# A change to a kernel

A Trainium2 kernel in raw Bass. Each change is traced through the code before it is run; then its result is given, and at the end why.

## The inputs

From the reference program:

~~~python
D_MODEL = 1024
BATCH = 1
SEQ = 1024
DEPTH = 1
N_META = 16
BLOCK = 128
META_PAD = BLOCK - N_META
CONV_CH = 256
CONV_K = 31
POOL_CH = 256
POOL_WINDOWS = (2, 4, 8, 16)
POOL_GROUPS = 4
POOL_GC = POOL_CH // POOL_GROUPS
POOL_OUT = D_MODEL // POOL_GROUPS
ATT_HEADS = 4
HEAD_DIM = 128
ATT_W = ATT_HEADS * HEAD_DIM
N_BRANCH = 3
D_IN = 2 * CONV_CH + POOL_CH + 3 * ATT_W + N_BRANCH * D_MODEL
D_FF = 3 * D_MODEL
FFN_K = 3
EPS = 1e-6
kernel_name = "hybrid_conv_pool_stickbreak_gated"
_drawn_inputs = setup_inputs
def setup_inputs(seed: int = 0) -> dict:
    key = jax.random.key(seed)
    ks = jax.random.split(key, 24)
    L = DEPTH
    return {
        "x": jax.random.normal(ks[0], (BATCH, SEQ, D_MODEL), jnp.float32),
        "meta": jax.random.normal(ks[1], (N_META, D_MODEL), jnp.float32),
        "norm1": 1.0 + 0.02 * jax.random.normal(ks[2], (L, D_MODEL), jnp.float32),
        "w_in": _w(ks[3], (L, D_MODEL, D_IN), D_MODEL),
        "conv_dw_w": _w(ks[4], (L, CONV_K, CONV_CH), CONV_K),
        "conv_dw_b": 0.02 * jax.random.normal(ks[5], (L, CONV_CH), jnp.float32),
        "conv_ln_g": 1.0 + 0.02 * jax.random.normal(ks[6], (L, CONV_CH), jnp.float32),
        "conv_ln_b": 0.02 * jax.random.normal(ks[7], (L, CONV_CH), jnp.float32),
        "w_conv_out": _w(ks[8], (L, CONV_CH, D_MODEL), CONV_CH),
        "b_conv_out": 0.02 * jax.random.normal(ks[9], (L, D_MODEL), jnp.float32),
        "w_pool_grp": _w(ks[10], (L, POOL_GROUPS, POOL_GC, POOL_OUT), POOL_GC),
        "pool_scale": 1.0 + 0.02 * jax.random.normal(ks[11], (L, D_MODEL), jnp.float32),
        "w_attn_out": _w(ks[12], (L, ATT_W, D_MODEL), ATT_W),
        "w_o": _w(ks[13], (L, D_MODEL, D_MODEL), D_MODEL),
        "norm2": 1.0 + 0.02 * jax.random.normal(ks[14], (L, D_MODEL), jnp.float32),
        "w_up": _w(ks[15], (L, D_MODEL, 2 * D_FF), D_MODEL),
        "ffn_dw_w": _w(ks[16], (L, FFN_K, 2 * D_FF), FFN_K),
        "ffn_dw_b": 0.02 * jax.random.normal(ks[17], (L, 2 * D_FF), jnp.float32),
        "w_down": _w(ks[18], (L, D_FF, D_MODEL), D_FF),
        "final_norm": 1.0 + 0.02 * jax.random.normal(ks[19], (D_MODEL,), jnp.float32),
    }
def setup_inputs(seed=0):
    import zlib
    import numpy as np
    out = dict(_drawn_inputs(seed))
    spreads = {}
    factors = {'norm1': 3.889,
     'conv_dw_b': 23.767,
     'conv_ln_g': 60.136,
     'conv_ln_b': 64.0,
     'b_conv_out': 46.184,
     'pool_scale': 6.392,
     'norm2': 13.122,
     'ffn_dw_b': 12.816,
     'final_norm': 8.053}
    for name, (base, spread) in spreads.items():
        noise = np.random.default_rng([zlib.crc32(name.encode()), seed]).standard_normal(out[name].shape)
        drawn = base * np.exp(spread * noise) if base else spread * noise
        out[name] = __import__('jax').numpy.asarray(drawn.astype(out[name].dtype))
    for name, factor in factors.items():
        out[name] = (out[name] * factor).astype(out[name].dtype)
    return out
~~~

## The kernel

This version passes the check below. Parts that the changes do not touch are left out, as marked.

~~~python
import concourse.bass as bass
from concourse import mybir
from contextlib import ExitStack
def hybrid_trunk_kernel(nc, x, meta, norm1, w_in, conv_dw_w, conv_dw_b, conv_ln_g, conv_ln_b, w_conv_out,
                        b_conv_out, w_pool_grp, pool_scale, w_attn_out, w_o, norm2, w_up, ffn_dw_w,
                        ffn_dw_b, w_down, final_norm, out):
    f32, f32r = mybir.dt.float32, mybir.dt.float32r
    ALU, ACT = mybir.AluOpType, mybir.ActivationFunctionType
    COPY = ACT.Copy
    P = 128
    SEQ, DM = x.shape[1], x.shape[2]
    NMETA = meta.shape[0]
    T = NMETA + SEQ
    KC = DM // P
    NT = -(-T // P)
    TP = NT * P
    REST = T - (NT - 1) * P
    TAPS, CONV = conv_dw_w.shape[1], conv_dw_w.shape[2]
    CC = CONV // P
    GRPS, GC, GOUT = w_pool_grp.shape[1:]
    POOLC = GRPS * GC
    WINDOWS = (2, 4, 8, 16)
    ATTW = w_attn_out.shape[1]
    DH = P
    HEADS = ATTW // DH
    FF = w_down.shape[1]
    FC = FF // P
    FTAPS = ffn_dw_w.shape[1]
    EPS = 1e-6
    SCALE = float(DH) ** -0.5
    COL_POOL = 2 * CONV
    COL_Q = COL_POOL + POOLC
    COL_K, COL_V, COL_GATE = COL_Q + ATTW, COL_Q + 2 * ATTW, COL_Q + 3 * ATTW
    THIRD = [(0, 352), (352, 344), (696, 344)]
    NU = len(THIRD)
    TW = THIRD[0][1]
    QW = T // 4
    TILES = [(i, n) for i in range(T // QW) for n in reversed(range((QW * (i + 1) - 2) // P + 1))]
    LAST = [n == 0 for _, n in TILES]
    FIRST = [k == 0 or TILES[k - 1][0] != TILES[k][0] for k in range(len(TILES))]
# ... lines 41 to 46 stand in the diff
    SPAN = [(0, 512), (512, 512), (1024, T - 1024)]
    C_N1, C_N2, C_BC, C_PS = 0, KC, 2 * KC, 3 * KC
    C_CB = 4 * KC
    C_LG, C_LB = C_CB + CC, C_CB + 2 * CC
    C_CW = C_CB + 3 * CC
    C_FW = C_CW + TAPS * CC
    C_FB = C_FW + FTAPS * 2 * FC
    NCOL = C_FB + 2 * FC
    SLOT_Q0 = 2 * CC
    SLOT_ATT = SLOT_Q0 + 3
    SLOT_MIX = SLOT_ATT + 3 * (HEADS - 1) + POOLC // P
    SLOT_OUT = SLOT_MIX + 4 * KC
    SLOT_FFN = SLOT_OUT + KC
    HALF_SLOTS = 6 + KC // 2
    SLOT_END = SLOT_FFN + 2 * FC + FC // 3 * (KC // 2)
    UNIT_Q0 = NU * SLOT_Q0
    UNIT_ATT = UNIT_Q0 + 3 * NU
    UNIT_MIX = UNIT_ATT + NU * HEADS + NU * (SLOT_MIX - SLOT_ATT)
    UNIT_OUT = UNIT_MIX + 2 * NU * 3 * KC
    UNIT_FFN = UNIT_OUT + NU * KC
    HALF_UP, HALF_DOWN = 6 * NU, NU * KC
    HALF_UNITS = HALF_UP + HALF_DOWN
    DVE_MIX = UNIT_MIX
    DVE_FFN = DVE_MIX + 3 * NU * KC
    ACT_OUT = 3 * NU * KC
    ACT_FFN = ACT_OUT + NU * KC
    def slot_att(h, j):
        return SLOT_ATT + 3 * h + j
    def unit_att(h):
        return UNIT_ATT + (4 * NU) * h
    def slot_left(n):
        if n < SLOT_Q0:
            return 2 * NU * (n // 2 + 1) - 1 + n % 2
        if n < SLOT_ATT:
            return UNIT_Q0 + NU * (n - SLOT_Q0 + 1)
        if n < SLOT_MIX:
            h = min((n - SLOT_ATT) // 3, HEADS - 1)
            return unit_att(h) + NU + NU * (n - slot_att(h, 0) + 1)
        if n < SLOT_OUT:
            c, j = divmod(n - SLOT_MIX, 4)
# ... lines 87 to 93 left out
    def fill_bound(h, idx):
        return KC * fillers(h) * min(idx, FILL_STEPS) // FILL_STEPS
    def fill_ended(h, idx):
        return range(fill_bound(h, idx - 1) // KC, fill_bound(h, idx) // KC) if idx >= 1 else range(0)
    def split_pieces(t, lag, parts):
        due = []
        for h in range(HEADS):
            for idx in range(NS):
                for f in fill_ended(h, idx):
                    piece = t - (h * NS + idx + lag)
# ... lines 104 to 108 left out
    with ctx:
        base = [-(-nc.sbuf_base // 32) * 32]
        def place(name, shape, dtype, at):
            return nc.alloc_sbuf_tensor_at(name, shape, dtype, offset=at)
        def take(name, shape, dtype=f32):
# ... lines 114 to 116 left out
            at = base[0]
            base[0] += -(-n // 32) * 32
# ... lines 119 to 130 left out
        HN = base[0]
        hn_hi = take("hn_hi", [P, KC, T], f32r)
        hn_lo = take("hn_lo", [P, KC, T], f32r)
        ATT = base[0]
        att_hi = take("att_hi", [P, HEADS, T], f32r)
        att_lo = take("att_lo", [P, HEADS, T], f32r)
        R = base[0]
# ... lines 138 to 150 left out
        R_TMP = R_V + 2 * UP
        W = -(-QW * B // 32) * 32
        zs = [place(f"zs{s}", [P, QW], f32, R_TMP + s * W) for s in range(3)]
        soft = [place(f"soft{s}", [P, QW], f32, R_TMP + (3 + s) * W) for s in range(2)]
        sp = place("sp", [P, QW], f32, R_TMP + 5 * W)
        sp_hi = [place(f"sp_hi{s}", [P, QW], f32r, R_TMP + (6 + s) * W) for s in range(2)]
        sp_lo = [place(f"sp_lo{s}", [P, QW], f32r, R_TMP + (8 + s) * W) for s in range(2)]
        att_w = [place(f"att_w{s}", [P, QW], f32, R_TMP + (10 + s) * W) for s in range(2)]
        a_hi = [place(f"a_hi{s}", [P, QW], f32r, R_TMP + (12 + s) * W) for s in range(2)]
        a_lo = [place(f"a_lo{s}", [P, QW], f32r, R_TMP + (14 + s) * W) for s in range(2)]
# ... lines 161 to 200 left out
        g_lo = place("g_lo", [P, RING, T], f32r, R + 14 * U)
        sq_out = [place(f"sq_out{s}", [P, DM], f32, HN + s * DM * B) for s in range(2)]
        y_out = [place(f"y_out{s}", [P, DM], f32, HN + (2 + s) * DM * B) for s in range(3)]
        psum = ctx.enter_context(nc.psum_tensor("psum", [P, 8, 512], f32))
        PZ, PU, PO = [3, 4], [5, 6], 7
        def sem(name):
            return ctx.enter_context(nc.semaphore(name))
        x_in = [sem(f"x_in{g}") for g in range(3)]
        params_in = sem("params_in")
        raw_in = [sem("raw_in0"), sem("raw_in1")]
        pool_w_in = sem("pool_w_in")
        x_again_in = sem("x_again_in")
        final_g_in = sem("final_g_in")
        stored = [sem(f"stored{s}") for s in range(3)]
        ident_set = sem("ident_set")
        masks32_set = sem("masks32_set")
        masks_set = sem("masks_set")
        cols_t = sem("cols_t")
        cols_set = sem("cols_set")
        glu_pad_set = sem("glu_pad_set")
        kv_pads_set = sem("kv_pads_set")
        pool_pad_set = sem("pool_pad_set")
        up_pads_set = sem("up_pads_set")
        pool_w_zeroed = sem("pool_w_zeroed")
        cnt_set = sem("cnt_set")
        x_ss = sem("x_ss")
        x_ms = sem("x_ms")
        x_std = sem("x_std")
        x_rstd = sem("x_rstd")
        xn_done = sem("xn_done")
        xt_done = sem("xt_done")
        hn_hi_done = sem("hn_hi_done")
        hn_done = sem("hn_done")
        w_hi_done = sem("w_hi_done")
        w_lo_done = sem("w_lo_done")
        unit_done = sem("unit_done")
        act_freed = sem("act_freed")
        dve_freed = sem("dve_freed")
        evac_hi = sem("evac_hi")
        sig_done = sem("sig_done")
# ... lines 241 to 257 stand in the diff
        o_hi_done = sem("o_hi_done")
        o_evac = sem("o_evac")
        mu_done = sem("mu_done")
        xc_done = sem("xc_done")
        sqc_done = sem("sqc_done")
        var_done = sem("var_done")
        stdc_done = sem("stdc_done")
        rstdc_done = sem("rstdc_done")
        yc_done = sem("yc_done")
        silu_done = sem("silu_done")
        s_hi_done = sem("s_hi_done")
        s_ready = sem("s_ready")
        win_chain = sem("win_chain")
        pooled_ready = sem("pooled_ready")
        mix_chain = sem("mix_chain")
        mix_done = sem("mix_done")
        mix_hi_done = sem("mix_hi_done")
        mix_split = sem("mix_split")
        h2_copied = sem("h2_copied")
        xt2_done = sem("xt2_done")
        res_done = sem("res_done")
        sqh_done = sem("sqh_done")
        ssum_done = sem("ssum_done")
        ss2_done = sem("ss2_done")
        std2_done = sem("std2_done")
        rstd2_done = sem("rstd2_done")
        scaled_done = sem("scaled_done")
        hn2_hi_done = sem("hn2_hi_done")
        hn2_done = sem("hn2_done")
        up_evac = sem("up_evac")
        tap_chain = sem("tap_chain")
        conv_done = sem("conv_done")
        gelu_done = sem("gelu_done")
        prod_done = sem("prod_done")
        g_hi_done = sem("g_hi_done")
        g_done = sem("g_done")
        ht_done = sem("ht_done")
        sso_done = sem("sso_done")
        mso_done = sem("mso_done")
# ... lines 297 to 383 left out
                    load_half(it * (2 * HALF_SLOTS) + (SLOT_FFN + 2 + half * HALF_SLOTS), it * 6 + 3 * half, 3)
            it = FC // 6 - 1
            for half in range(2):
                load_half(it * (2 * HALF_SLOTS) + (SLOT_FFN + 2 + half * HALF_SLOTS), it * 6 + 3 * half, 3 - half)
            for i in range(SEQ // P):
                e.wait_ge(y_done, i + 1)
                e.dma_start(out[0, i * P:(i + 1) * P, :], y_out[i % 3][:, :]).then_inc(stored[i % 3], 16)
            for s in range(3):
                e.wait_ge(stored[s], 16 * len(range(s, SEQ // P, 3)))
        @block.gpsimd
        def _(e):
            def split_lo(n):
                s = n % 2
                e.wait_ge(w_hi_done, n + 1)
                e.tensor_tensor(wl[s][:, :, :], raw[s][:, :, :], wh[s][:, :, :].bitcast(f32), ALU.subtract)\
                    .then_inc(w_lo_done, 1)
            def split_lo_at(s, n, tiles=KC):
                e.wait_ge(w_hi_done, n + 1)
                e.tensor_tensor(wl[s][:, 0:tiles, :], raw[s][:, 0:tiles, :], wh[s][:, 0:tiles, :].bitcast(f32),
                                ALU.subtract).then_inc(w_lo_done, 1)
            e.memset(ident[:, :], 0.0).then_inc(ident_set, 1)
            e.memset(ones[:, :], 1.0).then_inc(ident_set, 1)
            e.memset(eps[:, :], EPS).then_inc(ident_set, 1)
            e.wait_ge(ident_set, 3)
            e.affine_select(out=ident[:, :], in_=ident[:, :], compare_op=ALU.not_equal, fill=1.0, base=0,
                            pattern=[[-1, P]], channel_multiplier=1).then_inc(ident_set, 1)
            e.memset(mask32[:, :, :], -1.0).then_inc(masks32_set, 1)
            e.wait_ge(masks32_set, 1)
            e.affine_select(out=mask32[:, 0, :], in_=mask32[:, 0, :], compare_op=ALU.is_ge, fill=0.0, base=0,
                            pattern=[[-1, P]], channel_multiplier=1).then_inc(masks32_set, 1)
            e.affine_select(out=mask32[:, 1, :], in_=mask32[:, 1, :], compare_op=ALU.is_gt, fill=0.0, base=0,
                            pattern=[[1, P]], channel_multiplier=-1).then_inc(masks32_set, 1)
            e.memset(glu[:, :, 0:TAPS - 1], 0.0).then_inc(glu_pad_set, 1)
            e.iota(inv_cnt[:, :, :], pattern=[[0, CC], [1, LEFT]], base=1, channel_multiplier=0,
                   allow_small_or_imprecise_dtypes=True).then_inc(cnt_set, 1)
            split_lo(0)
            split_lo(1)
            e.wait_ge(xt_done, KC * len(GROUPS))
            for s in range(2):
# ... lines 423 to 440 stand in the diff
                    s, (k0, k1) = n % 2, PIECES[piece]
                    e.wait_ge(w_hi_done, n + 1)
                    ins = e.tensor_tensor(wl[s][:, k0:k1, :], raw[s][:, k0:k1, :], wh[s][:, k0:k1, :].bitcast(f32),
# ... lines 444 to 461 stand in the diff
                    e.tensor_tensor(a_lo[t % 2][:, :], att_w[t % 2][:, :], a_hi[t % 2][:, :].bitcast(f32),
                                    ALU.subtract).then_inc(a_split, 1)
                    lo_pieces(t)
            for t in range(STEPS, STEPS + 5):
                lo_pieces(t)
            e.wait_ge(o_evac, HEADS * (T // QW))
            e.memset(pool_w[:, :, :], 0.0).then_inc(pool_w_zeroed, 1)
            with e.Fori(0, KC) as c:
                n = SLOT_MIX + c * 4
                split_lo_at(0, n + 2)
                split_lo_at(1, n + 3, HEADS + CC + 1)
                split_lo_at(0, n + 4)
                split_lo_at(1, n + 5)
            for m in range(KC):
                split_lo(SLOT_OUT + 2 + m)
            split_lo(SLOT_FFN + 2)
            split_lo(SLOT_FFN + 3)
            def split_half(n, chunks, tail=0):
                for i in range(2 * chunks - 2):
                    split_lo_at(i % 2, n + i)
                for m in range(KC // 2):
                    split_lo_at(m % 2, n + (2 * chunks - 2 + m), 6)
                for i in range(2 - tail):
                    split_lo_at(i % 2, n + (2 * chunks - 2 + KC // 2 + i))
            with e.Fori(0, FC // 6 - 1) as it:
                for half in range(2):
                    split_half(it * (2 * HALF_SLOTS) + (SLOT_FFN + 4 + half * HALF_SLOTS), 3)
            n = SLOT_FFN + 4 + (FC // 6 - 1) * 2 * HALF_SLOTS
            split_half(n, 3)
            split_half(n + HALF_SLOTS, 2, tail=2)
        @block.scalar
        def _(e):
            raw_count = [0, 0]
            def split_hi(n, tiles=KC, dmas=1):
                s = n % 2
                raw_count[s] += 16 * dmas
                e.wait_ge(raw_in[s], raw_count[s])
                if n >= 2:
                    e.wait_ge(unit_done, slot_left(n - 2))
                e.activation(wh[s][:, 0:tiles, :], raw[s][:, 0:tiles, :], COPY).then_inc(w_hi_done, 1)
            def split_hi_at(s, left, raw_value, tiles=KC):
                e.wait_ge(raw_in[s], raw_value)
                e.wait_ge(unit_done, left)
                e.activation(wh[s][:, 0:tiles, :], raw[s][:, 0:tiles, :], COPY).then_inc(w_hi_done, 1)
# ... lines 506 to 519 left out
            def hn_hi_group(g):
                c0, cn = SPAN[g]
                for k in range(KC):
                    n = g * KC + k
                    if n == 0:
                        e.wait_ge(cols_set, 1)
                    e.wait_ge(xt_done, n + 1)
                    e.activation(hn_hi[:, k, c0:c0 + cn], psum[:, 3 + n % 4, 0:cn], COPY,
                                 scale=cols[:, C_N1 + k:C_N1 + k + 1]).then_inc(hn_hi_done, 1)
            def token_stats(g):
                i0, ni = GROUPS[g]
                e.wait_ge(x_in[g], (48, 16, 16)[g])
                for i in range(i0, i0 + ni):
                    r = P if i < NT - 1 else REST
                    if i >= 2:
                        e.wait_ge(x_ss, i - 1)
                    e.activation(junk[i % 2][0:r, :], xn[0:r, i, :], ACT.Square, accum_out=stat[0:r, i:i + 1])\
                        .then_inc(x_ss, 1)
                r = P if i0 < NT - 1 else REST
                e.wait_ge(x_ms, g + 1)
                e.activation(stat[0:r, NT + i0:NT + i0 + ni], stat[0:r, NT + i0:NT + i0 + ni], ACT.Sqrt)\
                    .then_inc(x_std, 1)
            token_stats(0)
            split_hi(0)
            split_hi(1)
            for g in range(3):
                if g < 2:
                    token_stats(g + 1)
                hn_hi_group(g)
            for c in range(CC):
                for tt, (t0, tw) in enumerate(THIRD):
                    n = NU * c + tt
                    e.wait_ge(unit_done, 2 * n + 2)
                    if n >= 2:
                        e.wait_ge(dve_freed, 2 * (n - 1))
                    e.activation(sig[n % 2][:, 0:tw], psum[:, unit_bank(2 * n + 1), 0:tw], ACT.Sigmoid)\
                        .then_inc(sig_done, 1)
                split_hi(2 * c + 2)
                split_hi(2 * c + 3)
            def qk_hi(u, dst, tt, scale):
                t0, tw = THIRD[tt]
# ... lines 561 to 580 stand in the diff
                        qk_hi(UNIT_Q0 + NU * j + tt, k_hi[0], tt, 1.0)
                split_hi(SLOT_Q0 + j + 2)
            e.preload_act_table_set("natural_log_exp_and_others")
            for tt in range(NU):
# ... lines 585 to 592 stand in the diff
                e.wait_ge(unit_done, u + 1)
                e.activation(v_hi[:, i0:i0 + ni, :],
                             psum[:, unit_bank(u), 0:ni * P].rearrange("p (n d) -> p n d", d=DH), COPY)\
                    .then_inc(evac_hi, 1)
            def hi_pieces(t):
                for n, piece in split_pieces(t, 0, 2):
                    s, half = n % 2, KC // 2
                    if piece == 0:
                        raw_count[s] += 16
                        e.wait_ge(raw_in[s], raw_count[s])
                        e.wait_ge(unit_done, slot_left(n - 2))
                    ks = slice(piece * half, (piece + 1) * half)
                    ins = e.activation(wh[s][:, ks, :], raw[s][:, ks, :], COPY)
                    if piece == 1:
                        ins.then_inc(w_hi_done, 1)
            v_hi_group(0, 0)
            v_hi_group(0, 1)
            split_hi(SLOT_Q0 + 4)
# ... lines 611 to 622 stand in the diff
                        hh, i = (t - 1) // NS, TILES[(t - 1) % NS][0]
                        e.wait_ge(o_mm, t)
                        e.activation(att_hi[:, hh, QW * i:QW * (i + 1)], psum[:, PO, 0:QW], COPY)\
                            .then_inc(o_hi_done, 1)
                    for f in fill_ended(h, idx):
                        if h < HEADS - 1 and f >= NU:
                            qk_hi(unit_att(h) + NU + f, (k_hi, q_hi)[f // NU - 1][(h + 1) % 2], f % NU,
                                  (1.0, SCALE)[f // NU - 1])
                    if h < HEADS - 1 and idx >= NS - 2:
                        v_hi_group(h + 1, idx - (NS - 2))
                    hi_pieces(t)
            e.wait_ge(o_mm, STEPS)
            e.activation(att_hi[:, HEADS - 1, T - QW:T], psum[:, PO, 0:QW], COPY).then_inc(o_hi_done, 1)
            RAW_MIX = list(raw_count)
            def gate_evac(c, j):
                t0, tw = THIRD[j % NU]
                u = c * (6 * NU) + (UNIT_MIX + j)
                e.wait_ge(unit_done, u + 1)
                e.activation(gate[:, j // NU, t0:t0 + tw], psum[:, unit_bank(j), 0:tw], ACT.Sigmoid)\
                    .then_inc(act_freed, 1)
            def splits_mix(c, which):
                left = c * (6 * NU) + (UNIT_MIX + (NU * (which + 1) if which < 3 else 6 * NU))
                if which == 0:
                    split_hi_at(0, left, c * 32 + (RAW_MIX[0] + 16))
                if which == 1:
                    e.wait_ge(raw_in[1], c * 48 + (RAW_MIX[1] + 32))
                    e.wait_ge(unit_done, left)
                    e.activation(wh[1][:, 0:HEADS + CC, :], raw[1][:, 0:HEADS + CC, :], COPY)
                    e.activation(raw[1][:, HEADS + CC, :], pool_w[:, bass.ds(c, 1), :].rearrange("p a n -> p (a n)"),
                                 COPY)
                    e.activation(wh[1][:, HEADS + CC, :], pool_w[:, bass.ds(c, 1), :].rearrange("p a n -> p (a n)"),
                                 COPY).then_inc(w_hi_done, 1)
                if which == 2:
                    split_hi_at(0, left, c * 32 + (RAW_MIX[0] + 32))
                if which == 3:
                    split_hi_at(1, left, c * 48 + (RAW_MIX[1] + 48))
            def load_branch_tiles(c):
                e.wait_ge(w_lo_done, c * 4 + (SLOT_MIX + 2))
                for k, kn, w in ((0, HEADS, w_attn_out), (HEADS, CC, w_conv_out)):
                    e.dma_start(raw[1][:, k:k + kn, :],
# ... lines 663 to 671 left out
            for tt, (t0, tw) in enumerate(THIRD):
                e.wait_ge(var_done, tt + 1)
                e.activation(std_cv[:, t0:t0 + tw], psum[:, (PU[1], PO, PZ[0])[tt], 0:tw], ACT.Sqrt,
                             scale=1.0 / CONV, bias=eps[:, :]).then_inc(stdc_done, 1)
# ... lines 676 to 684 left out
            for cc in range(CC):
                e.activation(cv[:, cc, :], cv[:, cc, :], ACT.Silu, scale=cols[:, C_LG + cc:C_LG + cc + 1],
                             bias=cols[:, C_LB + cc:C_LB + cc + 1]).then_inc(silu_done, 1)
            for cc in range(CC):
                e.wait_ge(silu_done, cc + 1)
                e.activation(s_hi[:, cc, :], cv[:, cc, :], COPY).then_inc(s_hi_done, 1)
# ... lines 691 to 700 left out
            for tt, (t0, tw) in enumerate(THIRD):
                e.wait_ge(mix_done, NU * (KC - 1) + tt + 1)
                for k in range(0, KC, KC // 2):
                    e.activation(mix_hi[:, k:k + KC // 2, t0:t0 + tw], mixed[:, k:k + KC // 2, t0:t0 + tw], COPY)\
# ... lines 705 to 708 left out
            def h2_copy(i, m, tt):
# ... lines 710 to 713 left out
                e.activation(h2[:, m, t0:t0 + tw], psum[:, unit_bank(i), 0:tw], COPY).then_inc(act_freed, 1)
# ... lines 715 to 734 left out
            for q, (c0, cn) in enumerate(SPAN):
                e.wait_ge(ss2_done, q + 1)
                e.activation(rstd2[:, c0:c0 + cn], psum[:, PZ[0] + q, 0:cn], ACT.Sqrt, scale=1.0 / DM,
                             bias=eps[:, :]).then_inc(std2_done, 1)
                for k in range(KC):
                    n = q * KC + k
                    e.wait_ge(scaled_done, n + 1)
                    e.activation(hn_hi[:, k, c0:c0 + cn], scaled[n % 2][:, 0:cn], COPY,
                                 scale=cols[:, C_N2 + k:C_N2 + k + 1]).then_inc(hn2_hi_done, 1)
            RAW_FFN = list(raw_count)
            def up_tile(ch, e6, which, u):
# ... lines 746 to 754 left out
                for tt, (t0, tw) in enumerate(THIRD):
                    e.wait_ge(unit_done, u + (tt + 1))
                    bank = psum[:, NU * which + tt, 0:tw]
                    e.activation(up[which][:, FTAPS - 1 + t0:FTAPS - 1 + t0 + tw], bank, COPY)
                    last = e.activation(dst[:, t0:t0 + tw], bank, ACT.Identity, scale=w2, bias=bb)
                    last.then_inc(act_freed, 1)
            def gelu_and_hi(ch, e6):
# ... lines 762 to 765 left out
                e.activation(g_hi[:, e6 % RING, :], acc[2 * (e6 % 2) + 1][:, :], COPY).then_inc(g_hi_done, 1)
# ... lines 767 to 807 left out
        def _(e):
# ... lines 809 to 841 left out
                n = NU * c + tt
                e.wait_ge(sig_done, n + 1)
                e.tensor_tensor(glu[:, c, TAPS - 1 + t0:TAPS - 1 + t0 + tw], psum[:, unit_bank(2 * n), 0:tw],
                                sig[n % 2][:, 0:tw], ALU.mult).then_inc(dve_freed, 2)
            def conv_tap(i):
                c, tap, half = i // (2 * TAPS), i // 2 % TAPS, i % 2
                ts = slice(half * T // 2, (half + 1) * T // 2)
                w = cols[:, C_CW + tap * CC + c:C_CW + tap * CC + c + 1]
                src = glu[:, c, tap + half * T // 2:tap + (half + 1) * T // 2]
                if tap == 0:
                    e.wait_ge(dve_freed, 2 * NU * (c + 1))
                    if c == 0:
                        e.wait_ge(glu_pad_set, 1)
                    e.tensor_scalar(cv[:, c, ts], src, w, cols[:, C_CB + c:C_CB + c + 1], ALU.mult, ALU.add)\
                        .then_inc(conv_chain, 1)
                else:
                    e.wait_ge(conv_chain, i - 1)
                    e.scalar_tensor_tensor(out=cv[:, c, ts], in0=src, scalar=w, in1=cv[:, c, ts],
                                           op0=ALU.mult, op1=ALU.add).then_inc(conv_chain, 1)
            taps = [0]
            def conv_taps(n):
                until = min(taps[0] + n, 2 * TAPS * CC)
                for i in range(taps[0], until):
                    conv_tap(i)
                taps[0] = until
            for tt in range(NU):
                glu_third(0, tt)
            for c in range(1, CC):
                for tt in range(NU):
                    conv_taps(10)
                    glu_third(c, tt)
            hi_seen = [0]
            def qk_lo(u, dst, hi, tt, scale):
                t0, tw = THIRD[tt]
                hi_seen[0] += 1
                e.wait_ge(evac_hi, hi_seen[0])
                e.scalar_tensor_tensor(out=dst[:, t0:t0 + tw], in0=psum[:, unit_bank(u), 0:tw], scalar=scale,
                                       in1=hi[:, t0:t0 + tw].bitcast(f32), op0=ALU.mult, op1=ALU.subtract)\
                    .then_inc(dve_freed, 1)
# ... lines 881 to 887 stand in the diff
                    e.wait_ge(sp_split, t)
                e.scalar_tensor_tensor(out=sp[:, :], in0=zs[t % 3][:, :], scalar=0.0, in1=soft[t % 2][:, :],
# ... lines 890 to 898 stand in the diff
                    .then_inc(sp_split, 1)
            for j in range(3):
                for tt, (t0, tw) in enumerate(THIRD):
                    u = UNIT_Q0 + NU * j + tt
                    if j == 0:
                        copy_unit(u, vt[:, t0:t0 + tw])
                    else:
                        qk_lo(u, (k_lo, q_lo)[j - 1][0], (k_hi, q_hi)[j - 1][0], tt, (1.0, SCALE)[j - 1])
                    if j < 2 or tt == 0:
                        conv_taps(5)
            softplus(0)
            softplus_split(0)
            def v_lo_group(h, g):
                u = unit_att(h) + g
                i0, ni = VGROUPS[g]
                hi_seen[0] += 1
                e.wait_ge(evac_hi, hi_seen[0])
                e.tensor_tensor(v_lo[:, i0:i0 + ni, :],
                                psum[:, unit_bank(u), 0:ni * P].rearrange("p (n d) -> p n d", d=DH),
                                v_hi[:, i0:i0 + ni, :].bitcast(f32), ALU.subtract).then_inc(dve_freed, 1)
            v_lo_group(0, 0)
            v_lo_group(0, 1)
# ... lines 921 to 933 stand in the diff
                        if h == HEADS - 1:
                            copy_unit(u, pool_in[:, f // NU, LEFT + t0:LEFT + t0 + tw])
                        elif f < NU:
                            copy_unit(u, vt[:, t0:t0 + tw])
# ... lines 938 to 950 stand in the diff
                    if idx == 1:
                        v_lo_group(h, 2)
                    if t >= 1 and LAST[(t - 1) % NS]:
                        hh, i = (t - 1) // NS, TILES[(t - 1) % NS][0]
                        n_o = hh * (T // QW) + i
                        e.wait_ge(o_hi_done, n_o + 1)
                        e.tensor_tensor(att_lo[:, hh, QW * i:QW * (i + 1)], psum[:, PO, 0:QW],
                                        att_hi[:, hh, QW * i:QW * (i + 1)].bitcast(f32), ALU.subtract)\
# ... lines 959 to 964 stand in the diff
                            att_hi[:, HEADS - 1, T - QW:T].bitcast(f32), ALU.subtract).then_inc(o_evac, 1)
            for tt, (t0, tw) in enumerate(THIRD):
                e.wait_ge(mu_done, tt + 1)
                for cc in range(CC):
                    e.scalar_tensor_tensor(out=cv[:, cc, t0:t0 + tw], in0=psum[:, (PZ[0], PZ[1], PU[0])[tt], 0:tw],
                                           scalar=-1.0 / CONV, in1=cv[:, cc, t0:t0 + tw],
                                           op0=ALU.mult, op1=ALU.add).then_inc(xc_done, 1)
            chained = [0]
            def link(ins):
                ins.then_inc(win_chain, 1)
                chained[0] += 1
                e.wait_ge(win_chain, chained[0])
            link(e.memset(win[0][:, 0:LEFT], 0.0))
            link(e.memset(win[1][:, 0:LEFT], 0.0))
            e.wait_ge(cnt_set, 1)
            for g in range(GRPS):
                part = inv_cnt[GC * (g % 2):GC * (g % 2) + GC, g // 2, :]
                link(e.tensor_scalar(part, part, float(WINDOWS[g]), None, ALU.min))
            link(e.reciprocal(inv_cnt[:, :, :], inv_cnt[:, :, :]))
            e.wait_ge(pool_pad_set, 1)
            for c in range(CC):
                lo_w, hi_w = WINDOWS[2 * c], WINDOWS[2 * c + 1]
                cur, w_ = pool_in[:, c, :], 1
                flip = 0
                while w_ < lo_w:
                    dst = win[flip]
                    link(e.tensor_tensor(dst[:, LEFT:LEFT + T], cur[:, LEFT:LEFT + T], cur[:, LEFT - w_:LEFT - w_ + T],
                                         ALU.add))
                    cur, flip, w_ = dst, 1 - flip, 2 * w_
                dst = win[flip]
                link(e.tensor_tensor(dst[GC:P, LEFT:LEFT + T], cur[GC:P, LEFT:LEFT + T],
                                     cur[GC:P, LEFT - w_:LEFT - w_ + T], ALU.add))
                link(e.tensor_copy(dst[0:GC, LEFT:LEFT + T], cur[0:GC, LEFT:LEFT + T]))
                link(e.tensor_tensor(dst[:, LEFT:2 * LEFT], dst[:, LEFT:2 * LEFT], inv_cnt[:, c, :], ALU.mult))
                link(e.tensor_tensor(dst[:, LEFT:2 * LEFT], dst[:, LEFT:2 * LEFT], pool_in[:, c, LEFT:2 * LEFT],
                                     ALU.subtract))
                link(e.scalar_tensor_tensor(out=dst[:, 2 * LEFT:LEFT + T], in0=dst[:, 2 * LEFT:LEFT + T],
                                            scalar=inv_cnt[:, c, LEFT - 1:LEFT], in1=pool_in[:, c, 2 * LEFT:LEFT + T],
                                            op0=ALU.mult, op1=ALU.subtract))
                link(e.tensor_copy(pooled_hi[:, c, :], dst[:, LEFT:LEFT + T]))
# ... lines 1005 to 1041 left out
            for tt, (t0, tw) in enumerate(THIRD):
                for b_, k in enumerate(range(0, KC, KC // 2)):
                    e.wait_ge(mix_hi_done, 2 * tt + b_ + 1)
# ... lines 1045 to 1047 left out
            for m in range(KC):
                for g, (c0, cn) in enumerate(SPAN):
# ... lines 1050 to 1052 left out
                    e.tensor_tensor(h2[:, m, c0:c0 + cn], h2[:, m, c0:c0 + cn], psum[:, PZ[0] + n % 5, 0:cn], ALU.add)\
# ... lines 1054 to 1161 left out
        def _(e):
# ... lines 1163 to 1215 left out
            def scores(t):
                h, (i, n) = t // NS, TILES[t % NS]
                p_ = h % 2
                if t >= 2:
                    e.wait_ge(z_copied, t - 1)
                if t % NS == 0:
                    e.wait_ge(dve_freed, UNIT_Q0 + 2 * NU + 1 if h == 0 else unit_att(h))
                    e.wait_ge(kv_pads_set, 5)
                ks, qs = slice(n * P, (n + 1) * P), slice(i * QW, (i + 1) * QW)
                passes(psum[:, PZ[t % 2], 0:QW], (k_hi[p_][:, ks], k_lo[p_][:, ks]), (q_hi[p_][:, qs], q_lo[p_][:, qs]),
                       True, True).then_inc(z_done, 1)
            def weigh(t):
                i, n = TILES[t % NS]
                e.wait_ge(a_split, t + 1)
                if FIRST[t % NS]:
                    n_o = (t // NS) * (T // QW) + i
                    if n_o >= 1:
                        e.wait_ge(o_evac, n_o)
                if t % NS == 0:
                    e.wait_ge(dve_freed, unit_att(t // NS) + NU)
                passes(psum[:, PO, 0:QW], (v_hi[:, n, :], v_lo[:, n, :]), (a_hi[t % 2][:, :], a_lo[t % 2][:, :]),
                       FIRST[t % NS], LAST[t % NS]).then_inc(o_mm, 1)
# ... lines 1238 to 1245 left out
            def filler(h, idx):
                for n in range(fill_bound(h, idx), fill_bound(h, idx + 1)):
# ... lines 1248 to 1264 left out
            for h in range(HEADS):
                for idx in range(NS):
                    t = h * NS + idx
                    bank = psum[:, PU[(HEADS * h + TILES[idx][0]) % 2], 0:QW]
                    e.wait_ge(sp_split, t + 1)
                    e.matmul(bank, neg_tri[:, :], sp_hi[t % 2][:, :], start=FIRST[idx], stop=False,
# ... lines 1271 to 1273 left out
                    if t + 2 < STEPS:
                        scores(t + 2)
                    filler(h, idx)
                    if not LAST[idx]:
# ... lines 1278 to 1284 left out
                    if idx == 0:
                        v_transposes(h, 2)
                    if h < HEADS - 1 and idx in (NS - 3, NS - 2):
                        v_transposes(h + 1, idx - (NS - 3))
            weigh(STEPS - 1)
# ... lines 1290 to 1324 left out
            for tt, (t0, tw) in enumerate(THIRD):
                for cc in range(CC):
                    last = e.matmul(psum[:, (PZ[0], PZ[1], PU[0])[tt], 0:tw], ones[:, :], cv[:, cc, t0:t0 + tw],
                                    start=cc == 0, stop=cc == CC - 1)
                last.then_inc(mu_done, 1)
            for tt, (t0, tw) in enumerate(THIRD):
                gate_unit(0, 0, tt)
                e.wait_ge(sqc_done, tt + 1)
                if tt == 1:
                    e.wait_ge(o_evac, HEADS * (T // QW))
                for cc in range(CC):
                    last = e.matmul(psum[:, (PU[1], PO, PZ[0])[tt], 0:tw], ones[:, :], sq_cv[:, cc, 0:tw],
# ... lines 1337 to 1349 left out
            def out_unit(i, m, tt):
                n = SLOT_OUT + m
                if i < 2 * NU:
                    for b_ in range(2):
                        e.wait_ge(mix_split, 2 * tt + b_ + 1)
# ... lines 1355 to 1361 left out
            def x_transposes(m):
                for g, (i0, ni) in enumerate(GROUPS):
# ... lines 1364 to 1366 left out
                    for i in range(i0, i0 + ni):
                        if i < NT - 1:
                            last = e.transpose(psum[:, PZ[0] + n % 5, (i - i0) * P:(i - i0 + 1) * P],
                                               x_again[:, i, m * P:(m + 1) * P], ident[:, :])
                        else:
                            last = e.transpose(psum[:, PZ[0] + n % 5, 0:REST], x_last[0:REST, m * P:(m + 1) * P],
# ... lines 1373 to 1387 left out
            for q, (c0, cn) in enumerate(SPAN):
                e.wait_ge(ssum_done, KC - 2 + q + 1)
                e.wait_ge(res_done, NU * KC)
                e.matmul(psum[:, PZ[0] + q, 0:cn], ones[:, :], sq_sum[:, c0:c0 + cn], start=True, stop=True)\
# ... lines 1392 to 1465 left out
~~~

## The check

Each version is built for the chip and then run in the instruction-level simulator with its race detector on. The run must end, and the outputs must be finite and agree with the reference within bounds. A version can fail by a data race, a semaphore race, a deadlock, NaN or inf, wrong values, a read of memory that it has not written, or a refusal by the build. The simulator fills memory that was never written with NaN and refuses most reads of bytes that still belong to an earlier tile. The race detector takes semaphore waits and drains, with what follows from them, as order. Queue order serves between TensorE's matmuls and transposes, except in the row-tile case below; on another engine it does not order a compute instruction's write after an earlier compute instruction's read, whatever the distance. It also counts as data races, when nothing orders them, two engines on one PSUM bank and 32-partition quadrant, reads included; two matmuls from different row tiles of one tiling mode into one bank and quadrant; and two Pool instructions in which different Q7 cores both read or both write the same 16 partitions, the cores being counted from each operand's start partition. A wait on an engine's compute instruction covers its earlier compute instructions. Most reads of SBUF or PSUM bytes last written under another tensor's name are refused, padding included.

## Change 1, to the kernel above

~~~diff
--- before.py
+++ after.py
@@ -41,6 +41,7 @@
     MASKED = [P * n + P - 1 >= QW * i for i, n in TILES]
     NS = len(TILES)
     STEPS = NS * HEADS
+    MASKED_Z = -1e30
     FILL_STEPS = NS - 3
     VGROUPS = [(i, 3) for i in reversed(range(0, NT, 3))]
     GROUPS = [(0, 4), (4, 4), (8, 1)]
@@ -241,17 +242,16 @@
         conv_chain = sem("conv_chain")
         z_done = sem("z_done")
         z_copied = sem("z_copied")
-        nabs_done = sem("nabs_done")
+        z_masked = sem("z_masked")
+        abs_done = sem("abs_done")
         exp_done = sem("exp_done")
         log_done = sem("log_done")
         sp_done = sem("sp_done")
-        sp_masked = sem("sp_masked")
         sp_hi_done = sem("sp_hi_done")
         sp_split = sem("sp_split")
         u_done = sem("u_done")
         logit_done = sem("logit_done")
         a_done = sem("a_done")
-        a_masked = sem("a_masked")
         a_hi_done = sem("a_hi_done")
         a_split = sem("a_split")
         o_mm = sem("o_mm")
@@ -423,18 +423,15 @@
                 e.memset(k_hi[s][:, T:TP].bitcast(f32), 0.0).then_inc(kv_pads_set, 1)
                 e.memset(k_lo[s][:, T:TP].bitcast(f32), 0.0).then_inc(kv_pads_set, 1)
             e.memset(vt[:, T:TP], 0.0).then_inc(kv_pads_set, 1)
-            for n in range(2, SLOT_ATT + 2):
+            for n in range(2, SLOT_ATT + 1):
                 split_lo(n)
-            masked_sp = [0]
-            masked_a = [0]
-            def causal(buf, t):
+            def mask_z(t):
                 i, n = TILES[t % NS]
-                return e.affine_select(out=buf[:, :], in_=buf[:, :], compare_op=ALU.is_gt, fill=0.0,
-                                       base=QW * i - P * n, pattern=[[1, QW]], channel_multiplier=-1)
-            def mask_sp(t):
                 if MASKED[t % NS]:
-                    e.wait_ge(sp_done, t + 1)
-                    causal(sp, t).then_inc(sp_masked, 1)
+                    e.wait_ge(z_copied, t + 1)
+                    e.affine_select(out=zs[t % 3][:, :], in_=zs[t % 3][:, :], compare_op=ALU.is_gt, fill=MASKED_Z,
+                                    base=QW * i - P * n, pattern=[[1, QW]], channel_multiplier=-1)\
+                        .then_inc(z_masked, 1)
             PIECES = ((0, 3), (3, 6), (6, KC))
             def lo_pieces(t):
                 for n, piece in split_pieces(t, 2, len(PIECES)):
@@ -444,18 +441,17 @@
                                           ALU.subtract)
                     if piece == len(PIECES) - 1:
                         ins.then_inc(w_lo_done, 1)
-            mask_sp(0)
+            mask_z(0)
+            mask_z(1)
+            split_lo(SLOT_ATT + 1)
             for h in range(HEADS):
                 if h == HEADS - 1:
                     e.wait_ge(conv_chain, 2 * TAPS * CC)
                     e.memset(pool_in[:, :, 0:LEFT], 0.0).then_inc(pool_pad_set, 1)
                 for idx in range(NS):
                     t = h * NS + idx
-                    if t + 1 < STEPS:
-                        mask_sp(t + 1)
-                    if MASKED[idx]:
-                        e.wait_ge(a_done, t + 1)
-                        causal(att_w[t % 2], t).then_inc(a_masked, 1)
+                    if t + 2 < STEPS:
+                        mask_z(t + 2)
                     e.wait_ge(a_hi_done, t + 1)
                     if t >= 2:
                         e.wait_ge(o_mm, t - 1)
@@ -561,20 +557,25 @@
                 e.wait_ge(unit_done, u + 1)
                 e.activation(dst[:, t0:t0 + tw], psum[:, unit_bank(u), 0:tw], COPY, scale=scale)\
                     .then_inc(evac_hi, 1)
+            seen_masks = [0]
+            def log_of(t):
+                b_ = soft[t % 2]
+                e.wait_ge(z_copied, t + 1)
+                if MASKED[t % NS]:
+                    seen_masks[0] += 1
+                    e.wait_ge(z_masked, seen_masks[0])
+                if t >= 2:
+                    e.wait_ge(sp_done, t - 1)
+                e.activation(b_[:, :], zs[t % 3][:, :], ACT.Abs).then_inc(abs_done, 1)
+                e.wait_ge(abs_done, t + 1)
+                e.activation(b_[:, :], b_[:, :], ACT.Exp, scale=-1.0).then_inc(exp_done, 1)
+                e.wait_ge(exp_done, t + 1)
+                e.activation(b_[:, :], b_[:, :], ACT.Ln, bias=1.0).then_inc(log_done, 1)
             def copy_z(t):
                 e.wait_ge(z_done, t + 1)
                 if t >= 3:
                     e.wait_ge(logit_done, t - 2)
-                e.activation(zs[t % 3][:, :], psum[:, PZ[t % 2], 0:QW], COPY)
-                if t >= 2:
-                    e.wait_ge(sp_done, t - 1)
-                e.activation(soft[t % 2][:, :], psum[:, PZ[t % 2], 0:QW], ACT.Abs).then_inc(z_copied, 1)
-            def exp_log(t):
-                b_ = soft[t % 2]
-                e.wait_ge(z_copied, t + 1)
-                e.activation(b_[:, :], b_[:, :], ACT.Exp, scale=-1.0).then_inc(exp_done, 1)
-                e.wait_ge(exp_done, t + 1)
-                e.activation(b_[:, :], b_[:, :], ACT.Ln, bias=1.0).then_inc(log_done, 1)
+                e.activation(zs[t % 3][:, :], psum[:, PZ[t % 2], 0:QW], COPY).then_inc(z_copied, 1)
             for j in range(2):
                 for tt in range(NU):
                     if j == 1:
@@ -585,8 +586,7 @@
                 qk_hi(UNIT_Q0 + 2 * NU + tt, q_hi[0], tt, SCALE)
                 if tt >= 1:
                     copy_z(tt - 1)
-                    if tt == 1:
-                        exp_log(0)
+                    log_of(tt - 1)
             def v_hi_group(h, g):
                 u = unit_att(h) + g
                 i0, ni = VGROUPS[g]
@@ -611,12 +611,12 @@
             for h in range(HEADS):
                 for idx in range(NS):
                     t = h * NS + idx
-                    if t + 1 < STEPS:
-                        exp_log(t + 1)
                     if t + 2 < STEPS:
                         copy_z(t + 2)
                     e.wait_ge(logit_done, t + 1)
                     e.activation(att_w[t % 2][:, :], att_w[t % 2][:, :], ACT.Exp).then_inc(a_done, 1)
+                    if t + 2 < STEPS:
+                        log_of(t + 2)
                     if idx == 1:
                         v_hi_group(h, 2)
                     if t >= 1 and LAST[(t - 1) % NS]:
@@ -881,7 +881,6 @@
             def copy_unit(u, dst):
                 e.wait_ge(unit_done, u + 1)
                 e.tensor_copy(dst, psum[:, unit_bank(u), 0:dst.shape[-1]]).then_inc(dve_freed, 1)
-            seen_masks = [0, 0]
             def softplus(t):
                 e.wait_ge(log_done, t + 1)
                 if t >= 1:
@@ -890,9 +889,6 @@
                                        op0=ALU.max, op1=ALU.add).then_inc(sp_done, 1)
             def softplus_split(t):
                 e.wait_ge(sp_done, t + 1)
-                if MASKED[t % NS]:
-                    seen_masks[0] += 1
-                    e.wait_ge(sp_masked, seen_masks[0])
                 e.tensor_copy(sp_hi[t % 2][:, :], sp[:, :]).then_inc(sp_hi_done, 1)
                 e.wait_ge(sp_hi_done, t + 1)
                 e.tensor_tensor(sp_lo[t % 2][:, :], sp[:, :], sp_hi[t % 2][:, :].bitcast(f32), ALU.subtract)\
@@ -921,13 +917,15 @@
             for h in range(HEADS):
                 for idx in range(NS):
                     t = h * NS + idx
+                    if t + 1 < STEPS:
+                        softplus(t + 1)
                     e.wait_ge(u_done, t + 1)
                     if t >= 2:
                         e.wait_ge(a_split, t - 1)
                     e.tensor_tensor(att_w[t % 2][:, :], psum[:, PU[(HEADS * h + TILES[idx][0]) % 2], 0:QW],
                                     zs[t % 3][:, :], ALU.add).then_inc(logit_done, 1)
                     if t + 1 < STEPS:
-                        softplus(t + 1)
+                        softplus_split(t + 1)
                     for f in fill_ended(h, idx):
                         u = unit_att(h) + NU + f
                         t0, tw = THIRD[f % NU]
@@ -938,13 +936,7 @@
                         else:
                             p_, j = (h + 1) % 2, f // NU - 1
                             qk_lo(u, (k_lo, q_lo)[j][p_], (k_hi, q_hi)[j][p_], f % NU, (1.0, SCALE)[j])
-                    if t + 1 < STEPS:
-                        softplus_split(t + 1)
-                    conv_taps(1)
                     e.wait_ge(a_done, t + 1)
-                    if MASKED[idx]:
-                        seen_masks[1] += 1
-                        e.wait_ge(a_masked, seen_masks[1])
                     if t >= 2:
                         e.wait_ge(o_mm, t - 1)
                     e.tensor_copy(a_hi[t % 2][:, :], att_w[t % 2][:, :]).then_inc(a_hi_done, 1)
@@ -959,6 +951,7 @@
                             .then_inc(o_evac, 1)
                     if h < HEADS - 1 and idx >= NS - 2:
                         v_lo_group(h + 1, idx - (NS - 2))
+                    conv_taps(1)
             n_o = HEADS * (T // QW)
             e.wait_ge(o_hi_done, n_o)
             e.tensor_tensor(att_lo[:, HEADS - 1, T - QW:T], psum[:, PO, 0:QW],
~~~

### Trace

1. Hunks in order.
- Constant `MASKED_Z = -1e30`.
- Semaphores: `z_masked` added, `nabs_done` renamed `abs_done`, `sp_masked` and `a_masked` removed.
- Pool: the prologue `split_lo` loop ends one slot earlier. `mask_z` masks `zs[t % 3]` in place and replaces `causal` and `mask_sp`.
- Pool: `mask_z(0)`, `mask_z(1)`, `split_lo(SLOT_ATT + 1)`, then `mask_z(t + 2)` in the loop. The mask on `att_w` goes.
- ScalarE: new `log_of` (Abs from `zs`, Exp, Ln into `soft[t % 2]`). `copy_z` is now one copy that increments `z_copied`.
- ScalarE prologue: `log_of(0)`, `log_of(1)`. In the loop `log_of(t + 2)` follows the Exp of `att_w`.
- VectorE: mask waits removed, `softplus(t + 1)` moved before the logit add, `softplus_split(t + 1)` after it, `conv_taps(1)` moved to the end of the trip.

2. Constants. T = 1040, QW = 260, KC = 8, CC = 2, NU = 3. Key tiles per i are (260(i+1) − 2)//128 + 1 = 3, 5, 7, 9, so NS = 24 and STEPS = 96. SLOT_Q0 = 4, SLOT_ATT = 7, UNIT_Q0 = 12, UNIT_ATT = 21. For i = 0, MASKED holds at n = 2, 1, 0 (383, 255, 127 ≥ 0), so t = 0, 1, 2 are masked. For i = 1, n = 4, 3, 2 are masked and n = 1, 0 (255, 127 < 260) are not.

3. Prologue cycle? ScalarE's `log_of(0)` waits for `z_masked` ≥ 1, which follows Pool's `split_lo(2..7)`. `split_lo(7)` waits for `w_hi_done` ≥ 8. ScalarE issues `split_hi` 0, 1, then 2..5, then `SLOT_Q0 + j + 2` = 6, 7, all before the q loop, which gives 8. `split_hi(SLOT_Q0 + 4)` = 8 comes after the logs, and Pool's `split_lo(8)` now follows both masks, so no cycle arises there. `copy_z(0)` needs `scores(0)`, which waits for `dve_freed` ≥ 19, the `qk_lo` of unit 18. `log_of(0)` stands after `qk_hi` of unit 19 and before that of unit 20. `log_of(1)` needs only `z_copied` 2 and `z_masked` 2, with no `sp_done` wait for t < 2. `copy_z(0)` and `copy_z(1)` stand where they stood. VectorE's `softplus(0)` waits for `log_done` 1 after the three q units. The prologue resolves.

4. Mask counts. Pool calls `mask_z` for t = 0, 1, then 2..95, in order. ScalarE's `log_of` runs for the same t in the same order, counting masked steps only: 1, 2, 3 at t = 0, 1, 2, then 4, 5, 6 at t = 3, 4, 5, no wait at t = 6, 7, then 7 at t = 8. One engine increments by 1, and the counts agree. `abs_done`, `exp_done` and `log_done` each reach t + 1 at `log_of(t)`.

5. Readers of `zs[t % 3]` against the mask. Abs waits for `z_copied` t + 1 and for the mask. `softplus(t)` waits for `log_done` t + 1, which follows the mask. The logit add of trip t waits for `u_done` t + 1. TensorE's matmuls for that step wait for `sp_split` t + 1, which follows `sp_done` t + 1, then `log_done`, then the mask. The `u_done` increment itself is in lines left out. Its name and position put it after the printed wait, and the old read of `zs` in this add had no other wait either. On the printed lines the chain holds.

6. Overwriting `zs[t % 3]`. `copy_z(t)` waits for `logit_done` t − 2, the add of step t − 3. That covers VectorE's earlier `softplus(t − 3)`. Is ScalarE's own Abs of step t − 3 ordered before this write? The add of t − 3 follows `log_done` t − 2 through the chain of step 5, and Ln follows Abs. The same chain covers Pool's mask of t − 3. For t = 5, slot 2 waits for `logit_done` 3, the add of t = 2. Closed.

7. `soft[t % 2]`. Abs of step t waits for `sp_done` t − 1, the `softplus(t − 2)` that read this slot after Ln of t − 2. Abs, Exp and Ln are chained by `abs_done` and `exp_done`. At t = 95, `log_of(95)` in trip 93 waits for `sp_done` 94, which is long given.

8. PSUM banks 3 and 4. `scores(t)` waits for `z_copied` t − 1. The copy that increments it is now the only reader of `PZ[t % 2]`, so the bank is free when the count arrives.

9. `sp`, a single buffer. `softplus(t + 1)` waits for `sp_split` t + 1, given by `softplus_split(t)` in the previous trip, or in the prologue for t = 0. The split waits for `sp_done`. Does the write of `sp_hi[(t + 1) % 2]` pass TensorE's reads of step t − 1? It follows `wait_ge(u_done, t + 1)` on the VectorE queue, and the Trainium skill, "TensorE: Matmul & The Clock Gate", states that matmuls complete in program order. Matmuls of step t − 1, including those under `if not LAST[idx]`, precede the step t matmuls. The hoisted `softplus` writes only `sp`, which TensorE does not read in the printed lines.

10. `att_w[t % 2]` without the mask. The add waits for `a_split` t − 1, Exp waits for `logit_done` t + 1, the `a_hi` copy waits for `a_done` t + 1, and Pool's subtract waits for `a_hi_done` t + 1. `a_split` t − 1 follows the Exp and copy of t − 2. No order depended on `a_masked` alone.

11. Steady-state cycle? Trip t on ScalarE: `copy_z(t + 2)` needs `z_done` t + 3 and `logit_done` t. Pool trip t: `mask_z(t + 2)` needs that copy, and Pool reaches it after its trip t − 1 subtract, which needs `a_hi_done` t from VectorE trip t − 1. Before that point VectorE needs `log_done` t + 1, from ScalarE trip t − 2, and `evac_hi` of fillers ended at idx − 1, from ScalarE trip t − 1, after `log_of(t + 1)`, whose mask came at the start of Pool trip t − 1. VectorE trip t needs `log_done` t + 2, from ScalarE trip t − 1. TensorE issues `scores(t + 2)` in its trip t after `sp_split` t + 1, from VectorE trip t − 1. In Pool trip t − 1, `lo_pieces` lags `hi_pieces` by 2 trips, so its `w_hi_done` wait points back. ScalarE trip t − 1's `qk_hi` needs filler units of TensorE trip t − 2. All edges point to earlier work. The positions of `weigh` and the filler waits are left out.

12. Conv taps. The total is 2·31·2 = 124. The prologue gives 30 + 35 = 65, and 59 trips finish the rest, before Pool's wait at h = 3 (t = 72). Moving the call to the trip's end leaves the count intact.

13. Values. For masked z = −1e30, Abs gives 1e30, Exp with scale −1 gives exp(−1e30) = 0, Ln(0 + 1) = 0, and max(z, 0) + 0 = 0. So `sp` is 0, as the old mask made it. The logit is u − 1e30, finite in fp32, and Exp gives 0. The predicate arguments equal those of `causal`. Unmasked entries see the same numbers, since `zs` is an fp32 copy of the PSUM scores. The Trainium skill, "ScalarE: Activation LUTs", lists abs among the functions in every table set. Pool's operand is in SBUF, which is legal.

14. Weighing. No unordered access, count mismatch or cycle turned up in the printed lines. The riskiest new access is Pool's in-place write to `zs`, read by two other engines. It is closed by `e.wait_ge(z_masked, seen_masks[0])` in `log_of` and by `e.wait_ge(logit_done, t - 2)` in `copy_z`. The remaining risk lies in the TensorE lines left out and in Exp at −1e30. The forecast is a pass.

Verdict before the run: it passes the check (chance of passing: 82 in 100).

### Result

The version passed the check.

## Why change 1 passed

A near version deadlocked:

~~~text
DeadlockException: Deadlock detected!
simulate(): machine quiescent with 27 timeline(s) still parked — deadlock:
  core 0 I-1388: parked on SemWait { wait: SyncWait { sync_type: semaphore, id: 141, ant_name: Some("z_masked"), wait_mode: sem_ge_imm, wait_value: Some(1), wait_reg: None }, receive_overhead_ns: 8 }
  core 0 I-166: parked on SemWait { wait: SyncWait { sync_type: semaphore, id: 132, ant_name: Some("w_lo_done"), wait_mode: sem_ge_imm, wait_value: Some(9), wait_reg: None }, receive_overhead_ns: 0 }
[cut]
~~~

From that version to this one:

~~~diff
--- before.py
+++ after.py
@@ -424,5 +424,5 @@
                 e.memset(k_lo[s][:, T:TP].bitcast(f32), 0.0).then_inc(kv_pads_set, 1)
             e.memset(vt[:, T:TP], 0.0).then_inc(kv_pads_set, 1)
-            for n in range(2, SLOT_ATT + 2):
+            for n in range(2, SLOT_ATT + 1):
                 split_lo(n)
             def mask_z(t):
@@ -444,4 +444,5 @@
             mask_z(0)
             mask_z(1)
+            split_lo(SLOT_ATT + 1)
             for h in range(HEADS):
                 if h == HEADS - 1:
~~~

The tight place is the prologue. The change makes ScalarE wait on Pool early: `log_of(0)` runs `e.wait_ge(z_masked, seen_masks[0])` before `split_hi(SLOT_Q0 + 4)`, slot 8, the ninth increment of `w_hi_done`. The rule comes from the code: Pool must reach `mask_z(0)` without needing an increment that ScalarE issues after that wait. `range(2, SLOT_ATT + 1)` ends at `split_lo(7)`, which needs `w_hi_done` 8, given by `split_hi` 0 to 7 before the q loop. `split_lo(SLOT_ATT + 1)` comes after both masks.

The near version kept `range(2, SLOT_ATT + 2)`. There `split_lo(8)` waits for `w_hi_done` 9 ahead of `mask_z(0)`, while ScalarE waits for `z_masked` 1 ahead of `split_hi(8)`: a cycle on every schedule. The message fits: I-1388 is parked on `z_masked` 1, a wait that only `log_of(0)` issues, and I-166 on `w_lo_done` 9, the count that `split_lo(8)` gives. Pool's own wait is not in the printed part.

The kernel before the change had the longer range too. It was safe because the mask waits stood on VectorE, and in the printed lines ScalarE reached `split_hi(8)` without waiting for a mask. Exp at −1e30 on a chip: not run.

The trace in hindsight. Step 3 decided it: it counted eight `split_hi` increments before the q loop and placed `split_lo(8)` after both masks, the very cycle that stopped the near version. Step 14 named the in-place write to `zs` as the riskiest place and left out this prologue order. Steps 5, 9 and 11 rested on TensorE lines left out: the `u_done` increment, the matmuls under `if not LAST[idx]`, the position of `weigh` and the filler waits. The result settles these, and the values from Exp at −1e30, for the simulator only.

To carry over. When a change gives one engine a new wait on a second engine's semaphore, list every wait on the second engine's queue ahead of that increment and check that no matching increment needs, directly or through another engine, anything that the first engine issues after its new wait. Count the prologue separately from the loop.
